# A change to a kernel

A Trainium2 kernel in Tile. Each change is traced through the code before it is run; then its result is given, and at the end why.

## The inputs

From the reference program:

~~~python
D_MODEL = 1024
BATCH = 1
SEQ = 512
DEPTH = 2
GRID_W = 64
CTX_LEN = 256
N_MIXERS = 2
N_ATTN_LAYERS = (DEPTH + N_MIXERS - 1) // N_MIXERS
N_RET_LAYERS = DEPTH // N_MIXERS
HEAD_DIM = 64
N_HEADS = D_MODEL // HEAD_DIM
N_KV_HEADS = N_HEADS // 4
GQA_GROUP = N_HEADS // N_KV_HEADS
WINDOW = 128
ATTN_BLOCK = 128
ATTN_PROJ = (N_HEADS + 2 * N_KV_HEADS) * HEAD_DIM
RET_HEADS = D_MODEL // 256
RET_QK_DIM = D_MODEL // RET_HEADS
RET_V_DIM = 2 * D_MODEL // RET_HEADS
RET_VWIDTH = 2 * D_MODEL
RET_CHUNK = 128
RET_PROJ = 2 * D_MODEL + 2 * RET_VWIDTH
D_FF = -(-8 * D_MODEL // (3 * 256)) * 256
ROPE_BASE = 10000.0
EPS = 1e-6
NEG_INF = -1e30
kernel_name = 'hybrid_swa_sink_retention_dit'
_drawn_inputs = setup_inputs
def setup_inputs(seed: int = 0) -> dict:
    key = jax.random.key(seed)
    ks = jax.random.split(key, 19)
    f32 = jnp.float32
    def nrm(k, shape, scale):
        return jax.random.normal(k, shape, f32) * scale
    gamma = 1.0 - 2.0 ** (-5.0 - np.arange(RET_HEADS))
    decay_init = jnp.asarray(np.log(gamma / (1.0 - gamma)), dtype=f32)
    return {
        'x': nrm(ks[0], (BATCH, SEQ, D_MODEL), 1.0),
        'c': nrm(ks[1], (BATCH, D_MODEL), 1.0),
        'ctx': nrm(ks[2], (BATCH, CTX_LEN, D_MODEL), 1.0),
        'c_ctx': nrm(ks[3], (D_MODEL,), 1.0),
        'ada_w': nrm(ks[4], (DEPTH, D_MODEL, 6 * D_MODEL), 0.5 * D_MODEL ** -0.5),
        'ada_b': nrm(ks[5], (DEPTH, 6 * D_MODEL), 0.02),
        'norm1_g': 1.0 + nrm(ks[6], (DEPTH, D_MODEL), 0.02),
        'norm2_g': 1.0 + nrm(ks[7], (DEPTH, D_MODEL), 0.02),
        'ffn_w_in': nrm(ks[8], (DEPTH, D_MODEL, 2 * D_FF), D_MODEL ** -0.5),
        'ffn_w_out': nrm(ks[9], (DEPTH, D_FF, D_MODEL), D_FF ** -0.5),
        'attn_w_qkv': nrm(ks[10], (N_ATTN_LAYERS, D_MODEL, ATTN_PROJ), D_MODEL ** -0.5),
        'attn_q_norm': 1.0 + nrm(ks[11], (N_ATTN_LAYERS, HEAD_DIM), 0.02),
        'attn_k_norm': 1.0 + nrm(ks[12], (N_ATTN_LAYERS, HEAD_DIM), 0.02),
        'attn_sink': nrm(ks[13], (N_ATTN_LAYERS, N_HEADS), 0.5),
        'attn_w_o': nrm(ks[14], (N_ATTN_LAYERS, N_HEADS * HEAD_DIM, D_MODEL), (N_HEADS * HEAD_DIM) ** -0.5),
        'ret_w_qkvg': nrm(ks[15], (N_RET_LAYERS, D_MODEL, RET_PROJ), D_MODEL ** -0.5),
        'ret_decay_logit': decay_init[None, None, :] + nrm(ks[16], (N_RET_LAYERS, 2, RET_HEADS), 0.01),
        'ret_gn_g': 1.0 + nrm(ks[17], (N_RET_LAYERS, RET_VWIDTH), 0.02),
        'ret_w_o': nrm(ks[18], (N_RET_LAYERS, RET_VWIDTH, D_MODEL), RET_VWIDTH ** -0.5),
    }
def setup_inputs(seed=0):
    import zlib
    import numpy as np
    out = dict(_drawn_inputs(seed))
    spreads = {}
    factors = {'norm1_g': 7.681,
     'norm2_g': 6.412,
     'attn_q_norm': 8.0,
     'attn_k_norm': 8.0,
     'attn_sink': 8.0,
     'ret_gn_g': 8.0}
    for name, (base, spread) in spreads.items():
        noise = np.random.default_rng([zlib.crc32(name.encode()), seed]).standard_normal(out[name].shape)
        drawn = base * np.exp(spread * noise) if base else spread * noise
        out[name] = jnp.asarray(drawn.astype(out[name].dtype))
    for name, factor in factors.items():
        out[name] = (out[name] * factor).astype(out[name].dtype)
    return out
~~~

## The kernel

This version passes the check below. Parts that the changes do not touch are left out, as marked.

~~~python
import math
from contextlib import ExitStack
import concourse.bass as bass
import concourse.tile as tile
from concourse import mybir
from concourse._compat import with_exitstack
F32 = mybir.dt.float32
F32R = mybir.dt.float32r
BF16 = mybir.dt.bfloat16
AF = mybir.ActivationFunctionType
ALU = mybir.AluOpType
P = 128
D = 1024
KT = D // P
SX = 512
SC = 256
# ... lines 17 to 21 left out
FFN_GROUPS = (2, 4, 4, 4, 4, 4)
RH = 4
EPS = 1e-6
UNITS = (4, 5, 8, 6)
WO_ADA = [(0, d) for d in range(7)] + [(1, 2)]
SPLIT_AT = (2, 4)
HALVES = (slice(0, 256), slice(256, 512))
C_ADAB = 0
C_G = C_ADAB + 96
C_QG = C_G + 32
C_KG = C_QG + 1
C_SINK = C_KG + 1
C_DEC = C_SINK + 16
C_GN = C_DEC + 8
C_EPS = C_GN + 16
C_C = C_EPS + 1
N_SMALL = C_C + 16
# ... lines 39 to 46 stand in the diff
    mult, add, sub = ALU.mult, ALU.add, ALU.subtract
    PSUM = bass.MemoryType.PSUM
    NTOK = (SX, SC)
    cp = ctx.enter_context(tc.tile_pool(name="cp", bufs=1, reuse_waits="tile"))
    rp = ctx.enter_context(tc.tile_pool(name="rp", bufs=1, reuse_waits="tile"))
    psJ = ctx.enter_context(tc.tile_pool(name="psJ", bufs=1, reuse_waits="tile", space=PSUM))
    def T(pool, cols, tag, bufs, dt=F32):
        return pool.tile([P, cols], dt, tag=tag, bufs=bufs, name=tag)
    def pj(n=512):
        return T(psJ, 512, "pj", 2)[:, :n]
# ... lines 57 to 63 left out
    mods = {(l, s): cp.tile([P, 6, 8], F32, name=f"mod{l}{s}") for l in range(2) for s in range(2)}
    acol = {(l, s, w): cp.tile([P, 8], F32, name=f"acol{l}{s}{w}")
# ... lines 66 to 75 left out
    def after(ins, others):
        for o in others:
            tc.add_manual_dep(ins.ins, o.ins.name, order, reason="table set turn")
# ... lines 79 to 82 left out
    def lnexp(*args, **kw):
        ins = nc.scalar.activation(*args, **kw)
        after(ins, [turn["pre"]])
        turn["lnexp"].append(ins)
    def silu(out_, in_):
        ins = nc.scalar.activation(out_, in_, AF.Silu)
        after(ins, turn["silu"][:1] or turn["lnexp"])
        turn["silu"].append(ins)
    def fold_gain(l, s, which, d0=0, d1=8):
        g0 = (2 * l + which) * 8
        nc.vector.scalar_tensor_tensor(acol[l, s, which][:, d0:d1], mods[l, s][:, 3 * which + 1, d0:d1], 1.0,
                                       gm2[:, g0 + d0:g0 + d1], add, mult)
    wpos, wsel = [0], [0]
    def w_raw(pool=None, bufs=2):
        raw = T(pool or rp, 1024, "wraw", bufs)
        nc.sync.dma_start(raw, wst[wpos[0]])
        wpos[0] += 1
        return raw
    def w_parts(pool, own=2):
        bufs = own
        if wsel[0] % (2 + own) < 2:
            pool, bufs = rp, 2
        wsel[0] += 1
        return T(pool, 1024, "whi", bufs, F32R), T(pool, 1024, "wlo", bufs, F32R)
    def next_w(pool, own=2, raw=None):
        raw = raw or w_raw()
        hi, lo = w_parts(pool, own)
        nc.scalar.copy(hi, raw)
        nc.vector.tensor_tensor(lo, raw, hi, op=sub)
        return hi, lo
    def mm3(o, w, x, first, last):
        whi, wlo = w
        xhi, xlo = x
        nc.tensor.matmul(o, whi, xhi, start=first, stop=False)
        nc.tensor.matmul(o, wlo, xhi, start=False, stop=False)
        return nc.tensor.matmul(o, whi, xlo, start=False, stop=last)
    def project(w, hs, o):
        for k in range(KT):
            mm3(o, (w[0][:, k * P:(k + 1) * P], w[1][:, k * P:(k + 1) * P]), hs[k], k == 0, k == KT - 1)
    def project_pair(ws, hs, os, between=None):
        for k in range(KT):
            for w, o in zip(ws, os):
                ins = mm3(o, (w[0][:, k * P:(k + 1) * P], w[1][:, k * P:(k + 1) * P]), hs[k], k == 0, k == KT - 1)
            if k == 2 and between:
                between([ins])
    def split(t, hi, lo):
        nc.scalar.copy(hi, t)
        return nc.vector.tensor_tensor(lo, t, hi, op=sub)
    def load_stream(s):
        res = []
# ... lines 133 to 143 left out
    def t_sq(n):
        return T(rp, 512, "sq", 2)[:, :n]
    def t_hn(n):
        return T(rp, 512, "hn", 2)[:, :n]
    def t_y(s):
        return T(rp, NTOK[s], f"y{s}", 1)
    def neg_half_rstd(y, z, tot, count):
        lnexp(y, tot, AF.Ln, scale=1.0 / count, bias=eps)
        lnexp(y, y, AF.Exp, scale=-0.5)
        nc.scalar.activation(z, y, AF.Square, scale=0.5 / math.sqrt(count))
        nc.vector.scalar_tensor_tensor(z, tot, count * EPS, z, add, mult)
        nc.vector.scalar_tensor_tensor(y, z, -0.75, y, add, mult)
    ssq = [None, None]
    def add_square(s, k, t, c=slice(None), eng=nc.vector, tmp=t_sq):
        if k == 0:
            if c.start in (None, 0):
                ssq[s] = t_y(s)
            return nc.scalar.activation(ssq[s][:, c], t[:, c], AF.Square)
        sq = tmp(NTOK[s])[:, c]
        ins = nc.scalar.activation(sq, t[:, c], AF.Square)
        eng.tensor_tensor(ssq[s][:, c], ssq[s][:, c], sq, op=add)
        return ins
    def rms(s, c=slice(None), bank=pj, behind=()):
        y = ssq[s][:, c]
        n = y.shape[1]
# ... lines 169 to 178 stand in the diff
        if t is None:
            t = t_hn(y.shape[1])
        nc.vector.scalar_tensor_tensor(t, res[k][:, c], acol[l, s, which][:, k:k + 1], y, mult, mult)
        hi, lo = h[0][:, c], h[1][:, c]
        b = mods[l, s][:, 3 * which, k:k + 1]
        nc.scalar.activation(hi, t, AF.Identity, bias=b)
        return nc.vector.scalar_tensor_tensor(lo, t, b, hi, add, sub)
    def norm_mod(l, s, which, res):
        h = []
        for k in range(KT):
            h.append(h_tiles(s))
            last = modulate(l, s, which, k, res, h[k])
        return h, last
# ... lines 192 to 214 stand in the diff
    ccol = cp.tile([P, 8, 32], F32, name="ccol")
    nc.vector.memset(ccol, 0.0)
    silu(ccol[:, :, 0:2], sm_t[:, C_C:C_C + 16].rearrange("p (k s) -> p k s", s=2))
    ln_exp_turn()
    def unit_load(u):
        w = []
# ... lines 221 to 240 stand in the diff
                nc.vector.tensor_tensor(mods[0, s][:, part, d0:d0 + 4], tv[:, s, :],
                                        sm_t[:, C_ADAB + 4 * u:C_ADAB + 4 * u + 4], op=add)
        return finish
    def ada_quarter_load(q):
        w = []
        for i in range(4):
            w.append(T(st_p, 1024, "adan", 8))
            nc.sync.dma_start(w[i], adaQ[q, i // 2, i % 2])
        return w
    def ada_quarter(q, w, fill):
        o = pT()[:, 0:256]
        for part in range(2):
            for k2 in range(4):
                for j in range(4):
                    k = 2 * k2 + j // 2
                    c0 = (k % 4) * 256 + j % 2 * P
                    nc.tensor.matmul(o[32 * j:32 * j + 32, part * P:(part + 1) * P], ccol[:, k, :],
                                     w[2 * part + k // 4][:, c0:c0 + P], start=k2 == 0, stop=k2 == 3)
        rows = T(cp, 256, "rows", 2)
        nc.scalar.copy(rows, o)
        fill()
        t = pT()[:, 0:256]
        for part in range(2):
            nc.tensor.transpose(t[:, part * P:(part + 1) * P], rows[:, part * P:(part + 1) * P], ident)
        tv = t.rearrange("p (f h d c) -> p c h f d", f=2, h=2, d=2)
        bias = sm_t[:, C_ADAB:C_ADAB + 16].rearrange("p (f d) -> p f d", f=2)[:, :, 2 * q:2 * q + 2]
# ... lines 267 to 273 left out
    akv = A.enter_context(tc.tile_pool(name="akv", bufs=1, reuse_waits="tile"))
    psS = ExitStack()
    ps_v = psS.enter_context(tc.tile_pool(name="psS", bufs=1, reuse_waits="tile", space=PSUM))
    St = ExitStack()
    st_p = St.enter_context(tc.tile_pool(name="st", bufs=1, reuse_waits="tile"))
    h = [[], []]
    raw = []
# ... lines 281 to 293 left out
    wq = [ada_quarter_load(0)]
# ... lines 295 to 319 left out
        rms(s, bank=pT)
    def hidden0(s, *ks, between=()):
        y, ts = ssq[s], []
# ... lines 323 to 340 left out
    def values(s, q, tiles=None):
        first = None
# ... lines 343 to 356 left out
        c1 = ada_quarter(0, wq[0], lambda: busy(256))
        busy(SX)
        hidden0(0, 0, 1, between=(split_low,))
# ... lines 360 to 366 left out
        c1 = ada_quarter(1, wq[1], lambda: values(0, 0, (0, 1)))
# ... lines 368 to 370 left out
        rms(1, bank=pT)
        keys(0, 1)
        c1 = ada_quarter(2, wq[2], lambda: values(0, 1, (0, 1)))
# ... lines 374 to 379 left out
        c1 = ada_quarter(3, wq[3], lambda: keys(1, 0))
# ... lines 381 to 385 left out
        c1 = ada_unit(UNITS[0], wu[0])
# ... lines 387 to 389 left out
        c1 = ada_unit(UNITS[1], wu[1])
# ... lines 391 to 395 left out
        c1 = ada_unit(UNITS[2], wu[2])
# ... lines 397 to 400 left out
        c1 = ada_unit(UNITS[3], wu[3])
    St.close()
    At = ExitStack()
    ap = At.enter_context(tc.tile_pool(name="ap", bufs=1, reuse_waits="tile"))
# ... lines 405 to 410 left out
        nc.scalar.activation(a, o, AF.Identity, scale=qk_gain[:, 1:2])
# ... lines 412 to 433 left out
    def make_q(j, raw=None):
# ... lines 435 to 442 left out
        def shape(s):
            n = NTOK[s]
            sq, qn = t_sq(n), t_hn(n)
            nc.scalar.activation(qn, o[s], AF.Identity, scale=qk_gain[:, 0:1])
            nc.scalar.activation(sq, o[s], AF.Square)
            sqs.append(sq)
            if s == 0:
                sw = t_y(s)
                nc.vector.stream_shuffle(sw, qn, swap16)
                nc.gpsimd.tensor_tensor(qn, qn, rope0[:, 0:512], op=mult)
                nc.vector.tensor_tensor(sw, sw, rope0[:, 512:1024], op=mult)
                nc.vector.tensor_tensor(qn, qn, sw, op=add)
            qa = T(ap, 512, "q", 9, F32R)
            if s == 0:
                qb = T(ap, 512, "q", 9, F32R)
            else:
                qa, qb = qa[:, 0:SC], qa[:, SC:2 * SC]
            nc.scalar.copy(qa[0:64, :], qn[0:64, :])
            nc.scalar.copy(qb[64:128, :], qn[64:128, :])
            nc.vector.tensor_tensor(qa[64:128, :], qn[0:64, :], qa[0:64, :], op=sub)
            nc.vector.tensor_tensor(qb[0:64, :], qn[64:128, :], qb[64:128, :], op=sub)
            q[2 * j, s] = qa
            q[2 * j + 1, s] = qb
# ... lines 466 to 489 left out
    wsel[0] = 2
# ... lines 491 to 515 left out
    psA2 = At.enter_context(tc.tile_pool(name="psA2", bufs=1, reuse_waits="tile", space=PSUM))
# ... lines 517 to 520 left out
    class Block:
# ... lines 522 to 527 left out
        def score(self, i):
# ... lines 529 to 546 left out
            for c0, w, m0, parts in runs:
                bank = pS()[:, :w]
# ... lines 549 to 577 left out
        def output(self):
            g, s, b = self.g, self.s, self.b
            O = pO()[:, :256]
            for ki, (t, tt) in enumerate(zip(self.keys, self.tt)):
                vg = vt[t][:, g * HD:(g + 1) * HD]
                f, l = ki == 0, ki == len(self.keys) - 1
                for e in range(2):
                    ins = nc.tensor.matmul(O[64 * e:64 * e + 64, :], vg, tt[:, 256 * e:256 * e + 256], start=f, stop=l)
                    if f:
                        tc.add_manual_dep(ins.ins, self.last.ins.name, run_dep, reason="value products in one run")
            if g == NKV - 1:
                if b == 0:
                    for e in range(2):
                        o_t[s][2 * g + e] = h_tiles(s)
                for e in range(2):
                    hi, lo = o_t[s][2 * g + e]
                    cs = slice(b * P, b * P + P)
                    split(O[:, e * P:e * P + P], hi[:, cs], lo[:, cs])
                return
            if b % 2 == 0:
                o_raw[g, s, b // 2] = T(rp, 512, "res", 12)
            dst = o_raw[g, s, b // 2].rearrange("p (e b q) -> p e b q", e=2, b=2)[:, :, b % 2, :]
            nc.vector.tensor_copy(dst, O.rearrange("p (e q) -> p e q", e=2))
    def attend(g, s, b):
        blk = Block(g, s, b)
        for i in range(4):
            blk.score(i)
        for ki in range(len(blk.keys)):
            blk.turn(ki)
# ... lines 607 to 618 stand in the diff
        piece()
    rope_key(kn[2])
    key_factor(2)
    for e in range(2):
        kx[2 + e] = key_parts(e, kn[2])
    dec = sm_t[:, C_DEC:C_DEC + 8]
    lg = cp.tile([P, 8], F32, name="lg")
    t1 = cp.tile([P, 8], F32, name="lg_t1")
    t2 = cp.tile([P, 8], F32, name="lg_t2")
    t3 = cp.tile([P, 8], F32, name="lg_t3")
    nc.scalar.activation(t1, dec, AF.Abs)
    lnexp(t1, t1, AF.Exp, scale=-1.0)
    nc.vector.tensor_scalar(t2, t1, 2.0, None, op0=add)
    nc.vector.reciprocal(t2, t2)
    nc.vector.tensor_tensor(t1, t1, t2, op=mult)
    nc.vector.tensor_tensor(t2, t1, t1, op=mult)
    NTERM = 10
    nc.vector.tensor_scalar(t3, t2, 1.0 / (2 * NTERM + 1), None, op0=mult)
    for k in range(NTERM - 1, 0, -1):
        nc.vector.scalar_tensor_tensor(t3, t3, 1.0 / (2 * k + 1), t2, add, mult)
    nc.vector.scalar_tensor_tensor(t3, t3, 1.0, t1, add, mult)
    nc.vector.tensor_scalar(t1, dec, 0.0, None, op0=ALU.min)
# ... lines 641 to 657 left out
    xr = load_stream(0)
    cres = load_stream(1)
    At.close()
    wo_p = A.enter_context(tc.tile_pool(name="wo", bufs=1, reuse_waits="tile"))
    cr = cond_rows(wo_p)
    wsel[0] = 0
    ada_wo = [(part, d) for part in (3, 4) for d in range(4, KT)]
    for d4 in range(0, KT, 4):
        w = [next_w(wo_p) for _ in range(4)]
        for s, res in ((0, xr), (1, cres)):
            for d in range(d4, d4 + 4):
                o = pj(NTOK[s])
                project(w[d - d4], o_t[s], o)
# ... lines 671 to 854 stand in the diff
    jt = T(qp, 1152, "jt", 1)
    nc.sync.dma_start(jt, jtab)
    def rope_pair(o, tag):
        res = []
        for op, f0, f1 in ((sub, cos1, sin1), (add, sin1, cos1)):
            a, b = t_hn(SX), t_sq(SX)
            nc.vector.tensor_tensor(a, o[0], f0, op=mult)
            nc.vector.tensor_tensor(b, o[1], f1, op=mult)
            nc.gpsimd.tensor_tensor(a, a, b, op=op)
            hi, lo = T(qp, 512, tag, 4, F32R), T(qp, 512, tag, 4, F32R)
            split(a, hi, lo)
            res.append((hi, lo))
        return res
    def strips(hd):
# ... lines 869 to 872 left out
        lnexp(dx[:, 0:384], jt[:, 0:384], AF.Exp, scale=nlb, bias=dcol[:, 2, hd:hd + 1])
        lnexp(dt_[:, 0:128], jt[:, 640:768], AF.Exp, scale=lf)
        lnexp(dt_[:, 128:256], jt[:, 768:896], AF.Exp, scale=lb)
        nc.vector.tensor_tensor(dt_[:, 0:256], dt_[:, 0:256], jt[:, 896:1152], op=mult)
        nc.vector.tensor_tensor(dx[:, 384:512], dt_[:, 0:128], dt_[:, 128:256], op=add)
        lnexp(dcx, jt[:, 0:640], AF.Exp, scale=lf, bias=dcol[:, 0, hd:hd + 1])
        lnexp(dt_, jt[:, 0:640], AF.Exp, scale=nlb, bias=dcol[:, 1, hd:hd + 1])
        nc.vector.tensor_tensor(dcx, dcx, dt_, op=add)
        return dx, dcx
    dx, dcx = strips(0)
    for hd in range(RH):
# ... lines 884 to 890 stand in the diff
                oo = pj()
                project(w, h[0], oo)
                o.append(oo)
        qh = rope_pair(o, "rq")
        wk = [next_w(qp), next_w(qp)]
        o = []
        for i in range(2):
            oo = pv()
            project(wk[i], h[0], oo)
            o.append(oo)
        kh = rope_pair(o, "rk")
        kch = []
        for i in range(2):
            oo = pj()[:, :SC]
            project(wk[i], h[1], oo)
            kk = T(qp, 512, "rkc", 2, F32R)
            split(oo, kk[:, 0:SC], kk[:, SC:])
            kch.append((kk[:, 0:SC], kk[:, SC:]))
        wv = [next_w(qp) for _ in range(4)]
        acc = [T(psR, 1024, "acc", 2), T(psR, 1024, "acc", 2)]
        ov = [acc[n // 2][:, (n % 2) * 512:(n % 2) * 512 + 512] for n in range(4)]
        def scores(m):
# ... lines 913 to 916 left out
            for k in range(KT):
                wk_ = wv[k // 2]
                cs = slice((k % 2) * 512, (k % 2) * 512 + 512)
                hi, lo = h[s][k]
# ... lines 921 to 926 left out
            kk = kh if s == 0 else kch
# ... lines 928 to 962 left out
        lnexp(r, var, AF.Ln, bias=eps)
# ... lines 964 to 975 left out
        for e in range(4):
            w = next_w(qp)
            go = pj()
            project(w, h[0], go)
            sg = T(qp, 512, "sg", 2)
            silu(sg, go)
            tp = pv()
# ... lines 983 to 986 left out
            hi, lo = T(qp, 512, "yt", 8, F32R), T(qp, 512, "yt", 8, F32R)
            split(sg, hi, lo)
            yt.append((hi, lo))
        w = []
        def out_tile(d, c):
            while len(w) * 2 <= d:
                w.append(next_w(qp))
            oo = pv()[:, c]
            for k in range(4):
                c0 = k * 256 + (d % 2) * P
                mm3(oo, (w[d // 2][0][:, c0:c0 + P], w[d // 2][1][:, c0:c0 + P]),
                    (yt[k][0][:, c], yt[k][1][:, c]), k == 0, k == 3)
            nc.vector.scalar_tensor_tensor(xr[d][:, c], oo, mods[1, 0][:, 2, d:d + 1], xr[d][:, c], mult, add)
        if hd < RH - 1:
            for d in range(KT):
# ... lines 1002 to 1008 stand in the diff
                out_tile(d, c)
                add_square(0, d, xr[d], c)
                if i == 1 and d == 1:
                    rms(0, HALVES[0])
                    for k in range(KT):
                        modulate(1, 0, 1, k, xr, hx[k], HALVES[0], hm[k][:, HALVES[0]])
        ahead = [[next_w(None), next_w(None)]]
        rms(0, HALVES[1])
# ... lines 1017 to 1023 stand in the diff
    ch = []
    for j in range(2):
        ch.append(_cols(qkv, 1024 + 128 * j, 128))
    wv = qkv[:, 1280:1536].reshape(KT, P, 256).transpose(1, 0, 2)
    ch += [wv[:, 0:4].reshape(P, 1024), wv[:, 4:8].reshape(P, 1024)]
    def q_tile(j):
        ch.append(_cols(qkv, 128 * j, 128))
    q_tile(0)
# ... lines 1032 to 1035 left out
    for d in range(KT):
        ch.append(_cols(wo0, 128 * d, 128))
    def ffn(w_in, w_out):
        def output(f0, gsz):
            nd = 1024 // (gsz * P)
            rows = w_out[f0 * P:(f0 + gsz) * P].reshape(gsz, P, D).transpose(1, 0, 2)
            for i in range(D // (nd * P)):
                ch.append(rows[:, :, i * nd * P:(i + 1) * nd * P].reshape(P, 1024))
        f0, prev = 0, None
        for gsz in FFN_GROUPS:
            for f in range(f0, f0 + gsz):
                ch.append(_cols(w_in, 128 * f, 128))
                ch.append(_cols(w_in, DFF + 128 * f, 128))
                if f == f0 and prev is not None:
                    output(*prev)
            prev = (f0, gsz)
            f0 += gsz
        output(*prev)
# ... lines 1054 to 1068 left out
def _angles(np, head_dim):
    ax = head_dim // 2
# ... lines 1071 to 1073 left out
    ac = ((pos % 64).astype(np.float32)[:, None] * inv).astype(np.float64)
# ... lines 1075 to 1089 left out
    cr, sr, cc, sc = _angles(np, 64)
# ... lines 1091 to 1093 left out
    cr, sr, cc, sc = _angles(np, 256)
# ... lines 1095 to 1106 left out
    crow = np.concatenate([c[0], c_ctx])[None]
# ... lines 1108 to 1120 left out
    adaN = np.ascontiguousarray(ada_w[0].reshape(4, 2, P, 12, 512).transpose(3, 0, 2, 1, 4).reshape(12, 4, P, D))
# ... lines 1122 to 1127 left out
def kernel(**inputs):
# ... lines 1129 to 1134 left out
    for name, a in arrs.items():
        arrays[f"in_{name}_dram"] = a
        args.append(nc.dram_tensor(f"in_{name}_dram", a.shape, mybir.dt.from_np(a.dtype),
                                   kind="ExternalInput").ap())
    args.append(nc.dram_tensor("out_0_dram", (P, KT, SX), F32, kind="ExternalOutput").ap())
# ... lines 1140 to 1144 left out
~~~

## The check

Each version is built for the chip and then run in the instruction-level simulator with its race detector on. The run must end, and the outputs must be finite and agree with the reference within bounds. A version can fail by a data race, a semaphore race, a deadlock, NaN or inf, wrong values, a read of memory that it has not written, or a refusal by the build. The simulator fills memory that was never written with NaN and refuses most reads of bytes that still belong to an earlier tile. Tile gives a tile its slot at its first write; tiles of one tag take their slots in the order in which the code first writes them, while other ready work may be reordered; a deadlock over slots is found when the kernel is built.

## Change 1, to the kernel above

~~~diff
--- before.py
+++ after.py
@@ -39,8 +39,7 @@
 NM = 7
 PRB = 7
 TTB = 6
-ADA_RATE = 3.5
-SHIFT_AT = 3
+ADA_RATE = 4.0
 @with_exitstack
 def dit_kernel(ctx, tc, xT, cT, crow, small, consts, masks, tabs0, tabs1, jtab, adaQ, adaN, adaT, wst, out):
     nc = tc.nc
@@ -169,10 +168,13 @@
         tot = bank()[:, :n]
         after(nc.tensor.matmul(tot, ones, y, start=True, stop=True), behind)
         neg_half_rstd(y, t_sq(n), tot, D)
+    hpool = [None]
+    def t_h(dt=F32R):
+        return T(hpool[0], 512, "h", 24, dt)
     def h_tiles(s):
-        hi = T(rp, 512, "h", 24, F32R)
+        hi = t_h()
         if s == 0:
-            return hi, T(rp, 512, "h", 24, F32R)
+            return hi, t_h()
         return hi[:, 0:SC], hi[:, SC:2 * SC]
     def modulate(l, s, which, k, res, h, c=slice(None), t=None):
         y = ssq[s][:, c]
@@ -192,23 +194,23 @@
     def gated_add(s, l, part, d, o, res):
         return nc.vector.scalar_tensor_tensor(res[d], o, mods[l, s][:, part, d:d + 1], res[d], mult, add)
     def cond_rows(pool):
-        cr = pool.tile([P, 2048], F32, name="crow_sb")
+        cr = T(pool, 2048, "crow", 1)
         nc.sync.dma_start(cr, crow.broadcast_to([P, 2048]))
         for i in range(2):
             silu(cr[:, i * 1024:(i + 1) * 1024], cr[:, i * 1024:(i + 1) * 1024])
         return cr
-    def ada_tile(l, part, d, streams, cr, pool, bufs, behind=()):
+    def ada_tile(l, part, d, streams, cr, behind=(), room=None):
         j = part * 8 + d
-        w = T(pool, 1024, "adaw", bufs)
+        w = T(room, 1024, "adaw", 4) if room else T(rp, 1024, "wraw", 2)
         nc.sync.dma_start(w, adaT[l, j])
         for s in streams:
-            junk = T(pool, 1024, "junk", 1, BF16)
+            junk = T(room, 1024, "junk", 1, BF16) if room else T(rp, 1024, "y0", 1, BF16)
             after(nc.vector.tensor_tensor_reduce(junk, w, cr[:, s * 1024:(s + 1) * 1024], 1.0,
                                                  sm_t[:, C_ADAB + l * 48 + j:C_ADAB + l * 48 + j + 1], mult, add,
                                                  mods[l, s][:, part, d:d + 1]), behind)
     A = ExitStack()
     psA = A.enter_context(tc.tile_pool(name="psA", bufs=1, reuse_waits="tile", space=PSUM))
-    hp = A.enter_context(tc.tile_pool(name="hA", bufs=1, reuse_waits="tile"))
+    hpool[0] = A.enter_context(tc.tile_pool(name="hA", bufs=1, reuse_waits="tile", side="right"))
     pT = lambda: T(psA, 512, "pT", 2)
     pO = lambda: T(psA, 512, "pO", 1)
     nc.sync.dma_start(cst, consts)
@@ -221,20 +223,18 @@
         for kk in range(4):
             w.append(T(st_p, 1024, "adan", 8))
             nc.sync.dma_start(w[kk], adaN[u, kk])
-        return w
-    def ada_unit(u, w):
+        return [t[:, a * 512:(a + 1) * 512] for t in w for a in range(2)]
+    def ada_unit(u, w, bank=pT):
         part, d0 = u // 2, u % 2 * 4
-        o = pT()[:, 0:P]
-        for kk in range(4):
-            for a in range(2):
-                for j in range(4):
-                    c0 = a * 512 + j * P
-                    nc.tensor.matmul(o[32 * j:32 * j + 32, :], ccol[:, 2 * kk + a, :], w[kk][:, c0:c0 + P],
-                                     start=kk + a == 0, stop=kk + a == 4)
+        o = bank()[:, 0:P]
+        for k in range(KT):
+            for j in range(4):
+                nc.tensor.matmul(o[32 * j:32 * j + 32, :], ccol[:, k, :], w[k][:, j * P:(j + 1) * P],
+                                 start=k == 0, stop=k == KT - 1)
         rows = T(cp, 256, "rows", 2)[:, 0:P]
         nc.scalar.copy(rows, o)
         def finish():
-            t = pT()[:, 0:P]
+            t = bank()[:, 0:P]
             nc.tensor.transpose(t, rows, ident)
             tv = t.rearrange("p (j c) -> p c j", c=32)
             for s in range(2):
@@ -607,12 +607,12 @@
         blk.output()
     def split_o(g):
         for e in range(2):
-            hi, lo = T(rp, 512, "h", 24, F32R), T(rp, 512, "h", 24, F32R)
+            hi, lo = t_h(), t_h()
             for bp in range(2):
                 cs = slice(bp * 256, bp * 256 + 256)
                 split(o_raw[g, 0, bp][:, e * 256:e * 256 + 256], hi[:, cs], lo[:, cs])
             o_t[0][2 * g + e] = (hi, lo)
-            oc = T(rp, 512, "h", 24, F32R)
+            oc = t_h()
             split(o_raw[g, 1, 0][:, e * 256:e * 256 + 256], oc[:, 0:SC], oc[:, SC:])
             o_t[1][2 * g + e] = (oc[:, 0:SC], oc[:, SC:])
     for piece in make_q(1):
@@ -671,184 +671,214 @@
                 ins = gated_add(s, 0, 2, d, o, res)
                 add_square(s, d, res[d])
                 if (s, d) in WO_ADA:
-                    ada_tile(0, *ada_wo.pop(0), (0, 1), cr, wo_p, 4, [ins])
+                    ada_tile(0, *ada_wo.pop(0), (0, 1), cr, [ins], wo_p)
                 if s == 1 and d == 4:
                     ln_exp_turn()
                     rms(0)
     assert not ada_wo
     A.close()
-    def ffn(l, streams, hs, halves, extra, done, ahead=(), hm=None, between=None):
-        F = ExitStack()
-        psF = F.enter_context(tc.tile_pool(name="psF", bufs=1, reuse_waits="tile", space=PSUM))
-        fp = F.enter_context(tc.tile_pool(name="fp", bufs=1, reuse_waits="tile"))
-        count = [0]
-        own = 4 if hm else 2
-        sA = []
-        def sums():
-            q1, q2 = HALVES
-            shift = mods[l, 0][:, 3]
-            sh2 = T(fp, 8, "sh2", 1)
-            nc.vector.tensor_tensor(sh2[:, 0:4], shift[:, 0:4], shift[:, 4:8], op=add)
-            for k in range(4):
-                t1, t2 = hm[k], hm[k + 4]
-                nc.vector.scalar_tensor_tensor(t2[:, q2], t1[:, q2], sh2[:, k:k + 1], t2[:, q2], add, add)
-                nc.vector.tensor_tensor(t1[:, q2], t1[:, q1], t1[:, q2], op=sub)
-                nc.vector.scalar_tensor_tensor(t1[:, q1], t2[:, q2], shift[:, k:k + 1], t1[:, q1], sub, sub)
-                nc.vector.scalar_tensor_tensor(t2[:, q1], t2[:, q1], shift[:, k + 4:k + 5], t1[:, q1], add, sub)
-                for t in (t2, t1):
-                    sA.append((T(fp, 512, "sA", 16, F32R), T(fp, 512, "sA", 16, F32R)))
-                    split(t, *sA[-1])
-        def operand_a(n):
-            if isinstance(n, int):
-                return lambda k: [a[:, HALVES[n % 2 if n < 3 else n == 3]] for a in sA[2 * k + (n in (2, 3))]]
-            c, k0 = HALVES[n[0] == "2"], 4 * (n[1] == "2")
-            return lambda k: [a[:, c] for a in hs[0][k0 + k]]
-        def hidden_seven(act):
-            g, u = w_raw(fp, 2), w_raw()
-            b = {"11": w_parts(fp, own)}
-            b["22"] = T(rp, 512, "h", 24, F32R), T(rp, 512, "h", 24, F32R)
-            b["14"], b["32"] = w_parts(fp, own), w_parts(fp, own)
-            l_, r_ = slice(0, 512), slice(512, 1024)
-            split(g, *b["11"])
-            nc.vector.tensor_tensor(g[:, l_], u[:, l_], g[:, l_], op=sub)
-            split(u[:, r_], *b["22"])
-            nc.vector.tensor_tensor(u[:, l_], u[:, r_], u[:, l_], op=sub)
-            nc.vector.tensor_tensor(u[:, r_], u[:, r_], g[:, l_], op=sub)
-            nc.vector.tensor_tensor(g[:, r_], g[:, r_], u[:, r_], op=sub)
-            split(u, *b["32"])
-            split(g, *b["14"])
-            def product(o, a, n, c0, first):
-                x = operand_a(a)
-                for k in range(4):
-                    ws = slice(c0 + k * P, c0 + (k + 1) * P)
-                    (whi, wlo), (xhi, xlo) = (a[:, ws] for a in b[n]), x(k)
-                    for i, (p, r) in enumerate(((whi, xhi), (wlo, xhi), (whi, xlo))):
-                        nc.tensor.matmul(o, p, r, start=first and k + i == 0, stop=k == 3 and i == 2,
-                                         skip_group_check=not first)
-            X, Y, Z = (T(psF, 512, n, 2)[:, 0:SC] for n in "XYZ")
-            t, up = t_hn(SX), t_sq(SX)
-            e1, e2 = T(rp, 512, "res", 12), T(rp, 512, "res", 12)
-            p1, z1, u2, u3 = e1[:, HALVES[0]], e1[:, HALVES[1]], e2[:, HALVES[0]], e2[:, HALVES[1]]
-            product(Y, "11", "11", 0, True)
-            nc.scalar.copy(p1, Y)
-            product(Z, 1, "14", 0, True)
-            nc.scalar.copy(z1, Z)
-            product(Y, 2, "32", 512, False)
-            nc.scalar.copy(u2, Y)
-            product(X, "12", "11", 512, True)
-            nc.vector.tensor_tensor(t[:, HALVES[0]], p1, X, op=add)
-            silu(t[:, HALVES[0]], t[:, HALVES[0]])
-            product(Y, 3, "32", 0, False)
-            nc.scalar.copy(u3, Y)
-            product(Z, 4, "22", 0, False)
-            nc.vector.tensor_tensor(up[:, HALVES[0]], u2, Z, op=add)
-            product(Y, "22", "14", 512, False)
-            nc.vector.tensor_tensor(up[:, HALVES[1]], u3, z1, op=add)
-            silu(t[:, HALVES[1]], Y)
-            nc.vector.tensor_tensor(t, t, up, op=mult)
-            hi, lo = T(fp, 512, "ax", 11, F32R), T(fp, 512, "ax", 11, F32R)
-            split(t, hi, lo)
-            act[0].append((hi, lo))
-            count[0] += 1
-        def hidden(act, first):
-            if hm and count[0] >= 3:
-                return hidden_seven(act)
-            w = ahead.pop(0) if ahead else [next_w(fp, own), next_w(fp, own)]
-            if hm and count[0] == 2:
-                sums()
-            if count[0] == SHIFT_AT:
-                wsel[0] += 2
-            for s, _ in streams:
-                n = NTOK[s]
-                if s == 0:
-                    gu = None if hm else T(psF, 1024, "gu", 2)
-                    hi, lo = T(fp, 512, "ax", 11, F32R), T(fp, 512, "ax", 11, F32R)
-                else:
-                    gu = T(psF, 512, "guc", 2)
-                    hl = T(fp, 512, "ac", 6, F32R)
-                    hi, lo = hl[:, 0:SC], hl[:, SC:]
-                go, uo = (gu[:, 0:n], gu[:, n:2 * n]) if gu else (T(psF, 512, "X", 2), T(psF, 512, "Y", 2))
-                for c in HALVES if count[0] < halves else (slice(0, n),):
-                    hc = [(a[:, c], b[:, c]) for a, b in hs[s]]
-                    if count[0] < max(halves, 1) and s == 0:
-                        project_pair(w, hc, (go[:, c], uo[:, c]), between if count[0] == 0 else None)
-                    else:
-                        project(w[0], hc, go[:, c])
-                        project(w[1], hc, uo[:, c])
-                t = (t_hn, t_sq)[s](n)
-                silu(t, go)
-                nc.vector.tensor_tensor(t, t, uo, op=mult)
-                last = split(t, hi, lo)
-                act[s].append((hi, lo))
-            extra(count[0], first, fp, [last])
-            count[0] += 1
-        def output(act, gsz, final):
-            nd = 1024 // (gsz * P)
-            w = []
-            def one(s, res, d):
-                while len(w) * nd <= d:
-                    w.append(next_w(fp, own))
-                wd = w[d // nd]
-                o = pj(NTOK[s])
-                for k in range(gsz):
-                    c0 = k * nd * P + (d % nd) * P
-                    mm3(o, (wd[0][:, c0:c0 + P], wd[1][:, c0:c0 + P]), act[s][k], k == 0, k == gsz - 1)
-                gated_add(s, l, 5, d, o, res)
-                if final:
-                    done(s, d, res[d])
-            if final:
-                for s, res in streams:
-                    for d in range(KT):
-                        one(s, res, d)
-            else:
-                for d in range(KT):
-                    for s, res in streams:
-                        one(s, res, d)
-        prev = None
-        for gsz in FFN_GROUPS:
-            act = {s: [] for s, _ in streams}
-            for f in range(gsz):
-                hidden(act, f == 0)
-                if f == 0 and prev is not None:
-                    output(*prev, False)
-            prev = (act, gsz)
-        output(*prev, True)
-        F.close()
-    gate2 = [(0, 5, d, (0, 1)) for d in range(KT)]
-    ada_q = [(1, part, d, (0, 1)) for part in (0, 1) for d in range(KT)]
-    ada_q += [(1, part, d, (0,)) for part in (2, 3, 4, 5) for d in range(KT)]
-    cr_f, ada_n = [None], [0]
-    def ada_step(i, first, pool, behind):
-        if i == 0:
-            cr_f[0] = cond_rows(pool)
-        for _ in range((2, 4, 2)[i] if i < 3 else 0):
-            ada_tile(*gate2.pop(0), cr_f[0], pool, 2, behind)
-        while not first and ada_q and ada_n[0] < ADA_RATE * (i - 2):
-            l, part, d, ss = ada_q.pop(0)
-            ada_n[0] += len(ss)
-            ada_tile(l, part, d, ss, cr_f[0], pool, 2, behind)
+    def product(o, a, b, c0, first):
+        for k in range(4):
+            ws = slice(c0 + k * P, c0 + (k + 1) * P)
+            (whi, wlo), (xhi, xlo) = (t[:, ws] for t in b), a(k)
+            for i, (p, r) in enumerate(((whi, xhi), (wlo, xhi), (whi, xlo))):
+                nc.tensor.matmul(o, p, r, start=first and k + i == 0, stop=k == 3 and i == 2,
+                                 skip_group_check=not first)
+    def quarter_sums(g, u):
+        l_, r_ = slice(0, 512), slice(512, 1024)
+        nc.vector.tensor_tensor(g[:, l_], u[:, l_], g[:, l_], op=sub)
+        nc.vector.tensor_tensor(u[:, l_], u[:, r_], u[:, l_], op=sub)
+        nc.vector.tensor_tensor(u[:, r_], u[:, r_], g[:, l_], op=sub)
+        nc.vector.tensor_tensor(g[:, r_], g[:, r_], u[:, r_], op=sub)
+    PLAIN = 4
+    WIDE = SX + SC
+    THIRDS = (slice(0, 384), slice(384, WIDE))
+    for s in range(2):
+        fold_gain(0, s, 1)
+    F = ExitStack()
+    psF = F.enter_context(tc.tile_pool(name="psF", bufs=1, reuse_waits="tile", space=PSUM))
+    hq = F.enter_context(tc.tile_pool(name="hq", bufs=1, reuse_waits="tile", side="right"))
+    fp = F.enter_context(tc.tile_pool(name="fp", bufs=1, reuse_waits="tile"))
+    quarter = lambda: T(hq, 768, "aq", 28, F32R)
+    parts = lambda t: (t[:, 0:384], t[:, 384:768])
+    bank = lambda n: T(psF, 512, n, 2)[:, 0:384]
+    fp32 = [T(fp, 2 * WIDE, "act", 5) for _ in range(4)]
+    tm = [fp32[k % 4][:, k // 4 * WIDE:(k // 4 + 1) * WIDE] for k in range(KT)]
+    A = {(k, i): parts(quarter()) for i in range(2) for k in range(KT)}
+    def shape(s, c, i, res):
+        for k in range(KT):
+            t = tm[k]
+            nc.vector.scalar_tensor_tensor(t[:, c], res[k], acol[0, s, 1][:, k:k + 1], ssq[s], mult, mult)
+            nc.scalar.activation(t[:, c], t[:, c], AF.Identity, bias=mods[0, s][:, 3, k:k + 1])
+            split(t[:, THIRDS[i]], *A[k, i])
+    def context_shape(behind):
+        rms(1, behind=behind)
+        shape(1, slice(SX, WIDE), 1, cres)
+    park = T(fp, 2048, "crow", 1)
+    def token_sums():
+        h1, h2 = THIRDS
+        for k in range(4):
+            t1, t2 = tm[k], tm[k + 4]
+            nc.vector.tensor_tensor(t2[:, h2], t1[:, h2], t2[:, h2], op=add)
+            nc.vector.tensor_tensor(t1[:, h2], t1[:, h1], t1[:, h2], op=sub)
+            nc.vector.tensor_tensor(t1[:, h1], t2[:, h2], t1[:, h1], op=sub)
+            nc.vector.tensor_tensor(park[:, k * 384:(k + 1) * 384], t2[:, h1], t1[:, h1], op=sub)
+            for n, t in ((1, t2[:, h2]), (3, t1[:, h2]), (2, t1[:, h1])):
+                S[n, k] = parts(quarter())
+                split(t, *S[n, k])
+    def last_sum():
+        for k in range(4):
+            S[4, k] = parts(quarter())
+            split(park[:, k * 384:(k + 1) * 384], *S[4, k])
+    S = {}
+    operand = {"11": lambda k: A[k, 0], "12": lambda k: A[k + 4, 0], "22": lambda k: A[k + 4, 1],
+               **{n: (lambda k, n=n: S[n, k]) for n in (1, 2, 3, 4)}}
+    def new_act():
+        return T(fp, 2 * WIDE, "act", 5, F32R)
+    def finish_half(a, i, t, up):
+        nc.vector.tensor_tensor(t, t, up, op=mult)
+        c = THIRDS[i]
+        split(t, a[:, c], a[:, c.start + WIDE:c.stop + WIDE])
+    def plain(f, w):
+        a = new_act()
+        if f == 0:
+            for i in range(2):
+                X, Y = bank("X"), bank("Y")
+                project_pair(w, [A[k, i] for k in range(KT)], (X, Y), None if i else context_shape)
+                t = t_hn(384)
+                silu(t, X)
+                finish_half(a, i, t, Y)
+            return a
+        ts = []
+        for i in range(2):
+            X = bank("X")
+            project(w[0], [A[k, i] for k in range(KT)], X)
+            ts.append(t_hn(384))
+            silu(ts[i], X)
+        for i in range(2):
+            Y = bank("Y")
+            project(w[1], [A[k, i] for k in range(KT)], Y)
+            finish_half(a, i, ts[i], Y)
+        return a
+    def seven():
+        g, u = w_raw(fp), w_raw()
+        b11 = w_parts(fp, 1)
+        b22 = T(fp, 512, "bhi", 1, F32R), T(fp, 512, "blo", 1, F32R)
+        split(g, *b11)
+        split(u[:, 512:1024], *b22)
+        quarter_sums(g, u)
+        b32, b14 = w_parts(fp, 1), w_parts(fp, 1)
+        split(u, *b32)
+        split(g, *b14)
+        X, Y, Z = bank("X"), bank("Y"), bank("Z")
+        c11, c12, c22, c21 = t_hn(384), t_hn(384), t_sq(384), t_sq(384)
+        a = new_act()
+        product(Y, operand["11"], b11, 0, True)
+        nc.scalar.copy(c11, Y)
+        product(X, operand["12"], b11, 512, True)
+        nc.vector.tensor_tensor(c11, c11, X, op=add)
+        silu(c11, c11)
+        product(Y, operand[2], b32, 512, False)
+        nc.scalar.copy(c12, Y)
+        product(Y, operand[3], b32, 0, False)
+        nc.scalar.copy(c22, Y)
+        product(Z, operand[1], b14, 0, True)
+        nc.vector.tensor_tensor(c22, c22, Z, op=add)
+        product(Y, operand["22"], b14, 512, False)
+        silu(c21, Y)
+        finish_half(a, 1, c21, c22)
+        product(Z, operand[4], b22, 0, False)
+        nc.vector.tensor_tensor(c12, c12, Z, op=add)
+        finish_half(a, 0, c11, c12)
+        return a
+    streams = ((0, xr, slice(0, SX)), (1, cres, slice(SX, WIDE)))
     def square_and_stats(s, d, t):
         add_square(s, d, t, eng=(nc.vector, nc.gpsimd)[s])
         if s == 1 and d == 1:
             ln_exp_turn()
             rms(0)
-    for s in range(2):
-        fold_gain(0, s, 1)
-    hx, _ = norm_mod(0, 0, 1, xr)
-    hc = []
-    def context_norm(l, which, to, behind, bank=pj):
-        rms(1, bank=bank, behind=behind)
-        to += norm_mod(l, 1, which, cres)[0]
-    ffn(0, ((0, xr), (1, cres)), (hx, hc), 0, ada_step, square_and_stats, between=lambda behind: context_norm(0, 1, hc, behind))
+    def output(acts, final):
+        gsz = len(acts)
+        nd = 1024 // (gsz * P)
+        w = []
+        def one(s, res, c, d):
+            while len(w) * nd <= d:
+                w.append(next_w(fp, 1))
+            wd = w[d // nd]
+            o = pj(NTOK[s])
+            for k in range(gsz):
+                c0 = k * nd * P + (d % nd) * P
+                mm3(o, (wd[0][:, c0:c0 + P], wd[1][:, c0:c0 + P]),
+                    (acts[k][:, c], acts[k][:, c.start + WIDE:c.stop + WIDE]), k == 0, k == gsz - 1)
+            gated_add(s, 0, 5, d, o, res)
+            if final:
+                square_and_stats(s, d, res[d])
+        if final:
+            for st in streams:
+                for d in range(KT):
+                    one(*st, d)
+        else:
+            for d in range(KT):
+                for st in streams:
+                    one(*st, d)
+    def unit(u):
+        w = [T(hq, 768, "aq", 28)[:, 0:512] for _ in range(KT)]
+        for k in range(KT):
+            nc.sync.dma_start(w[k], adaN[u, k // 2][:, k % 2 * 512:k % 2 * 512 + 512])
+        return ada_unit(u, w, pj)
+    ada_q = [(1, part, d, (0, 1)) for part in (0, 1) for d in range(KT)]
+    ada_q += [(1, part, d, (0,)) for part in (2, 3, 4, 5) for d in range(KT)]
+    ada_n = 0
+    wsel[0] = 0
+    ahead = [[next_w(fp, 1), next_w(fp, 1)]]
+    raw = w_raw(fp), w_raw()
+    second = w_parts(fp, 1), (T(fp, 1024, "wraw", 2, F32R), T(fp, 1024, "wraw", 2, F32R))
+    for r, w in zip(raw, second):
+        split(r, *w)
+    ahead.append(second)
+    shape(0, slice(0, SX), 0, xr)
+    f, prev, cr, c1 = 0, None, None, None
+    for gsz in FFN_GROUPS:
+        acts = []
+        for i in range(gsz):
+            if f < PLAIN:
+                w = ahead.pop(0) if ahead else [next_w(fp, 1), next_w(fp, 1)]
+                acts.append(plain(f, w))
+                if c1:
+                    c1()
+                c1 = unit(10 + f) if f < 2 else None
+                if f == 1:
+                    token_sums()
+            else:
+                if f == PLAIN:
+                    last_sum()
+                acts.append(seven())
+            if f == PLAIN:
+                cr = cond_rows(fp)
+            while f >= PLAIN and i and ada_q and ada_n < ADA_RATE * (f - PLAIN):
+                l, part, d, ss = ada_q.pop(0)
+                ada_n += len(ss)
+                ada_tile(l, part, d, ss, cr)
+            if i == 0 and prev is not None:
+                output(prev, False)
+            f += 1
+        prev = acts
+    assert not ada_q
+    output(prev, True)
+    F.close()
     for l, s, w in ((1, 0, 0), (1, 1, 0), (1, 0, 1)):
         fold_gain(l, s, w)
     wsel[0] = 0
     wq = [next_w(None), next_w(None)]
+    hpool[0] = ctx.enter_context(tc.tile_pool(name="hR", bufs=1, reuse_waits="tile", side="right"))
     R = ExitStack()
     psR = R.enter_context(tc.tile_pool(name="psR", bufs=1, reuse_waits="tile", space=PSUM))
     qp = R.enter_context(tc.tile_pool(name="qp", bufs=1, reuse_waits="tile"))
     pv = lambda: T(psR, 512, "pv", 2)
     h = [norm_mod(1, 0, 0, xr)[0], []]
+    def context_norm(behind):
+        rms(1, bank=pv, behind=behind)
+        h[1] += norm_mod(1, 1, 0, cres)[0]
     rope1 = T(qp, 1024, "rope1", 1)
     nc.sync.dma_start(rope1.rearrange("p (a n) -> p a n", a=2), tabs1)
     cos1, sin1 = rope1[:, 0:512], rope1[:, 512:1024]
@@ -884,7 +914,7 @@
         o = []
         if hd == 0:
             o = [pj(), pj()]
-            project_pair(wq, h[0], o, lambda behind: context_norm(1, 0, h[1], behind, pv))
+            project_pair(wq, h[0], o, context_norm)
         else:
             for i in range(2):
                 w = next_w(qp)
@@ -1002,7 +1032,7 @@
                 out_tile(d, slice(0, SX))
             continue
         hx = [h_tiles(0) for _ in range(KT)]
-        hm = [T(rp, 512, "h", 24) for _ in range(KT)]
+        hm = [t_h(F32) for _ in range(KT)]
         ln_exp_turn()
         for i, c in enumerate(HALVES):
             for d in range(KT):
@@ -1017,7 +1047,114 @@
         for k in range(KT):
             modulate(1, 0, 1, k, xr, hx[k], HALVES[1], hm[k][:, HALVES[1]])
     R.close()
-    ffn(1, ((0, xr),), (hx,), 2, lambda *_: None, lambda s, k, t: nc.sync.dma_start(out[:, k, :], t), ahead, hm)
+    F = ExitStack()
+    psF = F.enter_context(tc.tile_pool(name="psF", bufs=1, reuse_waits="tile", space=PSUM))
+    fp = F.enter_context(tc.tile_pool(name="fp", bufs=1, reuse_waits="tile"))
+    sA = []
+    def sums():
+        q1, q2 = HALVES
+        shift = mods[1, 0][:, 3]
+        sh2 = T(fp, 8, "sh2", 1)
+        nc.vector.tensor_tensor(sh2[:, 0:4], shift[:, 0:4], shift[:, 4:8], op=add)
+        for k in range(4):
+            t1, t2 = hm[k], hm[k + 4]
+            nc.vector.scalar_tensor_tensor(t2[:, q2], t1[:, q2], sh2[:, k:k + 1], t2[:, q2], add, add)
+            nc.vector.tensor_tensor(t1[:, q2], t1[:, q1], t1[:, q2], op=sub)
+            nc.vector.scalar_tensor_tensor(t1[:, q1], t2[:, q2], shift[:, k:k + 1], t1[:, q1], sub, sub)
+            nc.vector.scalar_tensor_tensor(t2[:, q1], t2[:, q1], shift[:, k + 4:k + 5], t1[:, q1], add, sub)
+            for t in (t2, t1):
+                sA.append((T(fp, 512, "sA", 16, F32R), T(fp, 512, "sA", 16, F32R)))
+                split(t, *sA[-1])
+    def operand_a(n):
+        if isinstance(n, int):
+            return lambda k: [a[:, HALVES[n % 2 if n < 3 else n == 3]] for a in sA[2 * k + (n in (2, 3))]]
+        c, k0 = HALVES[n[0] == "2"], 4 * (n[1] == "2")
+        return lambda k: [a[:, c] for a in hx[k0 + k]]
+    def new_act():
+        return T(fp, 512, "ax", 11, F32R), T(fp, 512, "ax", 11, F32R)
+    def plain(f, w):
+        act = new_act()
+        go, uo = T(psF, 512, "X", 2), T(psF, 512, "Y", 2)
+        for c in HALVES if f < 2 else (slice(0, SX),):
+            hc = [(a[:, c], b[:, c]) for a, b in hx]
+            if f < 2:
+                project_pair(w, hc, (go[:, c], uo[:, c]))
+            else:
+                project(w[0], hc, go[:, c])
+                project(w[1], hc, uo[:, c])
+        t = t_hn(SX)
+        silu(t, go)
+        nc.vector.tensor_tensor(t, t, uo, op=mult)
+        split(t, *act)
+        return act
+    def seven():
+        g, u = w_raw(fp, 2), w_raw()
+        b11 = w_parts(fp, 4)
+        b22 = t_h(), t_h()
+        b14, b32 = w_parts(fp, 4), w_parts(fp, 4)
+        split(g, *b11)
+        split(u[:, 512:1024], *b22)
+        quarter_sums(g, u)
+        split(u, *b32)
+        split(g, *b14)
+        X, Y, Z = (T(psF, 512, n, 2)[:, 0:SC] for n in "XYZ")
+        t, up = t_hn(SX), t_sq(SX)
+        e1, e2 = T(rp, 512, "res", 12), T(rp, 512, "res", 12)
+        p1, z1, u2, u3 = e1[:, HALVES[0]], e1[:, HALVES[1]], e2[:, HALVES[0]], e2[:, HALVES[1]]
+        product(Y, operand_a("11"), b11, 0, True)
+        nc.scalar.copy(p1, Y)
+        product(Z, operand_a(1), b14, 0, True)
+        nc.scalar.copy(z1, Z)
+        product(Y, operand_a(2), b32, 512, False)
+        nc.scalar.copy(u2, Y)
+        product(X, operand_a("12"), b11, 512, True)
+        nc.vector.tensor_tensor(t[:, HALVES[0]], p1, X, op=add)
+        silu(t[:, HALVES[0]], t[:, HALVES[0]])
+        product(Y, operand_a(3), b32, 0, False)
+        nc.scalar.copy(u3, Y)
+        product(Z, operand_a(4), b22, 0, False)
+        nc.vector.tensor_tensor(up[:, HALVES[0]], u2, Z, op=add)
+        product(Y, operand_a("22"), b14, 512, False)
+        nc.vector.tensor_tensor(up[:, HALVES[1]], u3, z1, op=add)
+        silu(t[:, HALVES[1]], Y)
+        nc.vector.tensor_tensor(t, t, up, op=mult)
+        act = new_act()
+        split(t, *act)
+        return act
+    def output(acts, final):
+        gsz = len(acts)
+        nd = 1024 // (gsz * P)
+        w = []
+        for d in range(KT):
+            while len(w) * nd <= d:
+                w.append(next_w(fp, 4))
+            wd = w[d // nd]
+            o = pj()
+            for k in range(gsz):
+                c0 = k * nd * P + (d % nd) * P
+                mm3(o, (wd[0][:, c0:c0 + P], wd[1][:, c0:c0 + P]), acts[k], k == 0, k == gsz - 1)
+            gated_add(0, 1, 5, d, o, xr)
+            if final:
+                nc.sync.dma_start(out[:, d, :], xr[d])
+    f, prev = 0, None
+    for gsz in FFN_GROUPS:
+        acts = []
+        for i in range(gsz):
+            if f < 3:
+                w = ahead.pop(0) if ahead else [next_w(fp, 4), next_w(fp, 4)]
+                if f == 2:
+                    sums()
+                acts.append(plain(f, w))
+            else:
+                if f == 3:
+                    wsel[0] += 2
+                acts.append(seven())
+            if i == 0 and prev is not None:
+                output(prev, False)
+            f += 1
+        prev = acts
+    output(prev, True)
+    F.close()
 def _cols(w, n0, n):
     return w[:, n0:n0 + n].reshape(KT, P, n).transpose(1, 0, 2).reshape(P, KT * n)
 def _weight_stream(np, qkv, wo0, ffn_in, ffn_out, qkvg, wo1):
~~~

### Trace

Step 1, inventory.
- Constants: `ADA_RATE` 3.5 to 4.0; `SHIFT_AT` removed.
- `h_tiles`, `split_o`: tag "h" (24) moves from `rp` to `hpool[0]`, a right-side pool.
- `cond_rows`: tag "crow". `ada_tile`: without `room` it uses `rp` "wraw" and "y0".
- `unit_load`/`ada_unit`: eight 512-column views, and a selectable bank.
- Layer 0 FFN: pools `psF`, `hq` ("aq", 28 x 768), `fp` ("act" 5 x 1536, "crow", "wraw" 2, "whi"/"wlo" 1, "bhi"/"blo" 1), with width 768 in two slices of 384 (`THIRDS`).
- Retention: pool `hR`, `context_norm`, `hm` through `t_h`.
- Layer 1 FFN: the old code inlined, with own 4.

Step 2, `ada_unit`. The view list is `[t[:, a*512...] for t in w for a in range(2)]`, so index k = 2kk+a, which matches the old `ccol[:, 2*kk+a]`. The old `stop=kk + a == 4` holds only at kk=3, a=1, that is k=7, so the groups are the same. In `unit(10)` and `unit(11)`, u//2=5 and d0 is 0 and 4: the second gate. `unit(11)` is finished by `c1()` after plain(2) and before the first `output`. The gate is written before it is read.

Step 3, PSUM. `psF` has X, Y, Z with 2 banks each = 6, plus pj 2 = 8. `psR` has acc 2 x 2 banks, pv 2, pj 2 = 8. Both fit exactly. Each output of 384 fp32 is 1536 B, inside a bank.

Step 4, SBUF. `hq` is 28 x 3072 = 86016 B. `fp` is 30720 + 8192 + 8192 + 8192 + 4096 = 59392 B. The printed tags of `rp` are wraw 8192, whi/wlo 16384, res 24576, sq 4096, hn 4096, y0 2048, y1 1024 = 60416 B. The sum is 205824 B against about 212992 B, which leaves 7168 B for `cp`. Some of `cp` is in left-out lines, so its total cannot be formed. What is printed (small 748, ccol 1024, rows 2048, mods 768, acol and lg a few hundred) does not exceed the rest.

Step 5, does "aq" run out? `A` takes 16 and unit(10) takes 8. unit(11) takes the last 4 and 4 that unit(10) frees. `token_sums` takes 12, the units' slots once their matmuls have read them: 16 + 12 = 28. `last_sum` takes 4 at f=4, when `A[0..3, 1]` had its last read in plain(3). The count holds.

Step 6, does "act" block at f=1? `fp32` holds 4 slots and plain(0) the fifth. The act tile of plain(1) needs `fp32[0]`, whose last accesses are in `token_sums`, which is written later. Those VectorE and ScalarE operations need tm, park and "aq" slots, and unit(11) needs pj and its DMAs. None needs the act tile of plain(1), nor a tag held behind it, so they can be issued ahead. Later, f=6 holds acts 2 to 6 = 5 tiles before `output` frees four. This suspicion does not produce a cycle.

Step 7, the prefetch. With `wsel=0`, two `next_w` take the `rp` pairs, and the third `w_parts(fp, 1)` takes the `fp` pair. `fp` "wraw" is written as raw[0], then hi, then lo. The lo tile reuses raw[0]'s slot after `split(raw[0], ...)` has read it. The weight order gate0, up0, gate1, up1 agrees with the `ch` order. `seven` needs three pairs, and 2 + 1 exist.

Step 8, `ada_q`. The streams sum to 16x2 + 32 = 64. At f=21 the bound is 4.0 x 17 = 68, so the queue empties and the assert holds. "crow" at f=4 reuses `park`, whose last read is in `last_sum`. A BF16 junk tile of 1024 columns is 2048 B, the size of y0.

Step 9, ordinary `output` in layer 0. With gsz=4, nd = 1024//512 = 2, so four pairs w[0..3] are used. `w.append(next_w(fp, 1))` draws from 2 `rp` slots and 1 `fp` slot. In the non-final order both streams finish d=0,1 before w[1] matters further. w[0] is then released before w[3] is needed at d=6. For gsz=2 there are two pairs. Both close.

Step 10, final `output(prev, True)`. `FFN_GROUPS` ends in 4, so again nd=2. The loop is `for st in streams: for d in range(KT): one(*st, d)`.
- Stream 0: d=0 takes w[0], d=2 takes w[1], d=4 takes w[2].
- At d=6, `while len(w) * nd <= d` asks for w[3].
- Stream 1: len(w)=4, nothing is loaded, and d=0,1 read w[0] again through `wd = w[d // nd]`.

All four pairs are therefore live at once. How many slots are there? `w_parts` with own=1 gives `wsel % 3 < 2` to `rp` (2 slots) and the rest to `fp` (1 slot). Four consecutive requests repeat the cycle of three:
- If w[0] is in `fp`, w[3] is too and needs that one slot.
- If w[0] is in `rp`, w[3] is the second `rp` request after it and needs w[0]'s slot.

In every phase w[3] waits for w[0]'s release. The removed code had own=2 for this layer, hence 2 + 2 = 4 slots, which just sufficed.

Step 11, can reordering save it? w[0] is released only after the stream 1 matmuls for d=0 and d=1, which read the same acts and w[0]. They write `o = pj(NTOK[s])`, tag "pj" with 2 slots. Tiles of one tag are first written in code order, so the pj tile of (s=0, d=6) comes before that of (s=1, d=0). The first write of (0,6) is a matmul on w[3]. The cycle is: w[3] waits for w[0]'s release, that waits for matmul (1,0), its pj tile waits for the first write of pj (0,6), and that waits for w[3]. Unlike step 6, a shared tag closes this loop.

Step 12, remaining places. Layer 1 calls `next_w(fp, 4)` and ends with one stream, so each w is released as d advances. Its `seven` takes b22 from `hR` "h": hx 16 + hm 8 = 24, and hm is free after `sums`. `wsel[0] += 2` at f=3 repeats the old shift. No further fault is seen there.

Step 13, weighing. The slot cycle in layer 0's final output does not depend on timing and is found at build, before any simulated value or race. The unformed `cp` total is the only rival that could refuse the build earlier. The forecast is a deadlock over the "whi"/"wlo" slots.

Verdict before the run: it deadlocks (chance of passing: 4 in 100).

### Result

The version deadlocked.

~~~text
DeadlockException: Deadlock detected!
Tile whi_9091 (needed by I-9093, InstTensorCopy from kernel.py::109) is waiting for a slot of tag 'whi' (without tag= or offset=, a tile's tag is its name) of pool 'rp' (bufs=2); all of that tag's slots are held by whi_8972, whi_9051.
Tile wraw_9285 (needed by I-9286, InstDMACopy from kernel.py::97) is waiting for a slot of tag 'wraw' (without tag= or offset=, a tile's tag is its name) of pool 'rp' (bufs=2); all of that tag's slots are held by wraw_9089, wraw_9279.
If the tiles on a line above must be live at the same time, raise bufs= for their tag or give some of them another tag.
  line 1277, in kernel: with tile.TileContext(nc) as tc:
~~~

## Trying a fix

Steps 10 and 11 found it: whi_9091 is w[3], whi_8972 and whi_9051 are w[0] and w[2], w[1] holds the `fp` slot. wraw_9089 feeds w[3]; wraw_9279 and wraw_9285 are the later `wq` loads. A fourth pair is needed; the idle "crow" slot supplies it.

~~~diff
--- before.py
+++ after.py
@@ -804,5 +804,11 @@
         def one(s, res, c, d):
             while len(w) * nd <= d:
-                w.append(next_w(fp, 1))
+                if final and len(w) == 3:
+                    last_raw = w_raw()
+                    pair = T(fp, 2048, "crow", 1, F32R)
+                    w.append((pair[:, 0:1024], pair[:, 1024:2048]))
+                    split(last_raw, *w[-1])
+                else:
+                    w.append(next_w(fp, 1))
             wd = w[d // nd]
             o = pj(NTOK[s])
~~~

Three pairs plus the 2048-column "crow" slot hold all four weights until stream 1 ends. `cr` has its last read once `ada_q` empties, by f=20, and no byte is added; own=2 would add 8192 B where about 7168 remain. The stream-major order that `rms(0)` needs stays, as does the weight order. The main risk is a fault in retention or layer 1 that the deadlock hid, though their printed counts close. Chance of passing: 85 in 100.

The patched version passed the check.

The run confirms that four live pairs fit once w[3] takes the "crow" slot, and that the printed counts of retention and layer 1 close; the patched version was not run on a chip. The patch cures the fault for the check. It gives up none of the change, but w[3] must wait for the last read of `cr`. "about 7168 remain" is false: step 4 leaves 7168 B before `cp` is counted.

## Why change 1 failed

The deciding rule, that tiles of one tag are first written in code order, comes from the stated check. It keeps stream 1's "pj" tiles behind the one that w[3] must fill, so no reordering can release w[0] early. Before the change `own = 4 if hm else 2` gave layer 0 two slots of its own beside the two in `rp`, exactly the four pairs that the stream-by-stream pass keeps live.

On a chip. The build stops while the instructions are being ordered, so no program exists and nothing reaches a chip.

The trace in hindsight. The forecast was right. Step 10 decided it, by counting four live pairs against three slots in every phase, and step 11 closed the cycle through "pj".

Step 12 is false where it says `wsel[0] += 2` at f=3 "repeats the old shift". In the old layer 1, `if hm and count[0] >= 3: return hidden_seven(act)` left before `if count[0] == SHIFT_AT`, so that shift ran in layer 0 alone. The new code adds it to layer 1 and drops it from layer 0. The patched version keeps both edits and passes.

Step 4 rested on left-out `cp` lines. The patched version keeps the same pools and sizes, which settles that doubt about space.

To carry over. When a change lowers the slots of a rotating weight tag, count the tiles live at once in each loop order separately. A final pass that runs stream by stream keeps every weight tile until the last stream has read it.
